# A change to a kernel

A Trainium2 kernel in Tile. Each change is traced through the code before it is run; then its result is given, and at the end why.

## The inputs

From the reference program:

~~~python
D_MODEL = 1024
BATCH = 1
SEQ = 512
DEPTH = 1
D_FOURIER = D_MODEL // 2
FOURIER_GROUPS = 4
D_SSM = D_MODEL // 2
SSM_GROUP = 16
SSM_GROUPS = D_SSM // SSM_GROUP
SSM_STATE = 64
N_DIRECTIONS = 2
DT_MIN = 1e-3
DT_MAX = 1e-1
N_BRANCHES = 2
D_IN = D_FOURIER + D_SSM + N_BRANCHES * D_MODEL
N_EXPERTS = 16
D_EXPERT = 2816
EC_CAPACITY = 2
PLE_DIM = 256
RMS_EPS = 1e-6
kernel_name = 'hybrid_fourier_s5_expert_choice_block'
_drawn_inputs = setup_inputs
def setup_inputs(seed: int = 0) -> dict:
    key = jax.random.key(seed)
    ks = jax.random.split(key, 24)
    def nrm(k, shape, scale):
        return jax.random.normal(k, shape, jnp.float32) * scale
    L = DEPTH
    G, N = SSM_GROUPS, SSM_STATE
    return {
        'x': nrm(ks[0], (BATCH, SEQ, D_MODEL), 1.0),
        'p': nrm(ks[1], (DEPTH, BATCH, SEQ, PLE_DIM), 1.0),
        'g_mix': 1.0 + nrm(ks[2], (L, D_MODEL), 0.01),
        'w_in': nrm(ks[3], (L, D_MODEL, D_IN), D_MODEL ** -0.5),
        'w_fourier': nrm(ks[4], (L, D_FOURIER, D_MODEL), D_FOURIER ** -0.5),
        'ssm_a_re': -0.5 + nrm(ks[5], (L, N_DIRECTIONS, G, N), 0.01),
        'ssm_a_im': math.pi * jnp.arange(N, dtype=jnp.float32) + nrm(ks[6], (L, N_DIRECTIONS, G, N), 0.01),
        'ssm_log_dt': jax.random.uniform(ks[7], (L, N_DIRECTIONS, G), jnp.float32,
                                         math.log(DT_MIN), math.log(DT_MAX)),
        'ssm_b_re': nrm(ks[8], (L, N_DIRECTIONS, G, N, SSM_GROUP), (2 * SSM_GROUP) ** -0.5),
        'ssm_b_im': nrm(ks[9], (L, N_DIRECTIONS, G, N, SSM_GROUP), (2 * SSM_GROUP) ** -0.5),
        'ssm_c_re': nrm(ks[10], (L, N_DIRECTIONS, G, SSM_GROUP, N), SSM_STATE ** -0.5),
        'ssm_c_im': nrm(ks[11], (L, N_DIRECTIONS, G, SSM_GROUP, N), SSM_STATE ** -0.5),
        'ssm_d': nrm(ks[12], (L, D_SSM), 1.0),
        'w_glu': nrm(ks[13], (L, D_SSM, 2 * D_MODEL), D_SSM ** -0.5),
        'w_out': nrm(ks[14], (L, D_MODEL, D_MODEL), D_MODEL ** -0.5),
        'g_ffn': 1.0 + nrm(ks[15], (L, D_MODEL), 0.01),
        'w_router': nrm(ks[16], (L, D_MODEL, N_EXPERTS), D_MODEL ** -0.5),
        'w_exp_gate': nrm(ks[17], (L, N_EXPERTS, D_MODEL, D_EXPERT), D_MODEL ** -0.5),
        'w_exp_up': nrm(ks[18], (L, N_EXPERTS, D_MODEL, D_EXPERT), D_MODEL ** -0.5),
        'w_exp_down': nrm(ks[19], (L, N_EXPERTS, D_EXPERT, D_MODEL), D_EXPERT ** -0.5),
        'g_ple': 1.0 + nrm(ks[20], (L, D_MODEL), 0.01),
        'w_ple_gate': nrm(ks[21], (L, D_MODEL, D_MODEL), D_MODEL ** -0.5),
        'w_ple_proj': nrm(ks[22], (L, PLE_DIM, D_MODEL), PLE_DIM ** -0.5),
        'g_final': 1.0 + nrm(ks[23], (D_MODEL,), 0.01),
    }
def setup_inputs(seed=0):
    import zlib
    import numpy as np
    out = dict(_drawn_inputs(seed))
    spreads = {}
    factors = {'g_mix': 7.202,
     'ssm_a_re': 27.376,
     'ssm_b_re': 3.505,
     'ssm_b_im': 3.344,
     'ssm_c_re': 3.53,
     'ssm_c_im': 3.298,
     'g_ffn': 6.582,
     'g_ple': 64.0,
     'g_final': 33.876,
     'w_ple_gate': 3.059}
    for name, (base, spread) in spreads.items():
        noise = np.random.default_rng([zlib.crc32(name.encode()), seed]).standard_normal(out[name].shape)
        drawn = base * np.exp(spread * noise) if base else spread * noise
        out[name] = __import__('jax').numpy.asarray(drawn.astype(out[name].dtype))
    for name, factor in factors.items():
        out[name] = (out[name] * factor).astype(out[name].dtype)
    return out
~~~

## The kernel

This version passes the check below. Parts that the changes do not touch are left out, as marked.

~~~python
import math
from contextlib import ExitStack, contextmanager
import numpy as np
import concourse.bass as bass
import concourse.tile as tile
from concourse import mybir
from concourse._compat import with_exitstack
F32 = mybir.dt.float32
F32R = mybir.dt.float32r
BF16 = mybir.dt.bfloat16
I32 = mybir.dt.int32
AF = mybir.ActivationFunctionType
OP = mybir.AluOpType
AX = mybir.AxisListType
PSUM = bass.MemoryType.PSUM
DRAM = bass.MemoryType.DRAM
SEQ = 512
D = 1024
DIN = 3072
# ... lines 20 to 25 stand in the diff
def token_of():
    part = np.arange(128)
    return (8 * (part % 64) + 4 * (part // 64))[:, None] + np.arange(4)[None, :]
def fourier_positions():
    c = np.arange(64)
    pos = [8 * c[:32], 8 * c[:32] + 4]
    for t in (1, 2, 3):
        pos.append(8 * c + t)
    pos.append(np.array([256]))
    return np.concatenate(pos)
def host_constants():
    tok = token_of()
    k = fourier_positions()
    ang = 2.0 * np.pi * ((tok[:, :, None] * k[None, None, :]) % SEQ) / SEQ
    seq = np.concatenate([np.cos(ang), np.sin(ang[:, :, 1:256])], axis=2)
    ch = np.arange(128)
    a2 = 2.0 * np.pi * ((ch[:, None] * ch[None, :]) % 128) / 128
    chan = np.concatenate([np.cos(a2), np.sin(a2)], axis=1) / 128.0
    cols = tok.T.reshape(-1)
    before = tok[:, :, None] > cols[None, None, :]
    slot = np.tile(np.arange(64), (128, 2))
    return {
        "seq_table": seq.astype(np.float32),
# ... lines 49 to 54 stand in the diff
def exp_sin_cos_coefficients():
    h = np.linspace(1e-3, np.pi / 2, 4001)
    xs = h * h
    s = np.polynomial.polynomial.polyfit(xs, (np.sin(h) / h - 1.0) / xs, 5, w=xs)
    c = np.polynomial.polynomial.polyfit(xs, (np.cos(h) - 1.0 + xs / 2) / (xs * xs), 4, w=xs * xs)
    return list(s), list(c)
SIN_C, COS_C = exp_sin_cos_coefficients()
MAGIC = 12582912.0
LOG2E = 1.4426950408889634
LN2_HI = 0.693359375
LN2_LO = -2.12194440054690583e-4
TWO_PI = 2.0 * math.pi
PI_1 = 6.28125
PI_2 = float(np.float32(1.9353071795864769e-3).view(np.int32) & ~0xFFF) and float(
    np.int32(np.float32(1.9353071795864769e-3).view(np.int32) & ~0xFFF).view(np.float32))
PI_3 = TWO_PI - PI_1 - PI_2
def dap(t, off, ap):
    return bass.AP(tensor=t.tensor, offset=t.offset + off, ap=[list(a) for a in ap])
def bview(a, dims):
    return bass.AP(tensor=a.tensor, offset=a.offset, ap=[list(a.ap[0])] + [list(d) for d in dims])
@with_exitstack
def block_kernel(ctx, tc, ins, cst, out, n_exp=NE, dbg=None, upto="end"):
    nc = tc.nc
    V, S, T, Q, GP = nc.vector, nc.scalar, nc.tensor, nc.sync, nc.gpsimd
    dbg = dbg or {}
    def dump(name, ap, idx=None):
        if name in dbg:
# ... lines 82 to 93 stand in the diff
                kw["bufs"] = bufs
# ... lines 95 to 100 stand in the diff
        old = tc.cur_priority
        tc.cur_priority = lanes.get(base, base)
        yield
        lanes[base] = tc.cur_priority
        tc.cur_priority = old
    URGENT, MAIN, BACK = 10000, 1000000, 2000000
    PREP = MAIN + 30
    tc.cur_priority = MAIN
# ... lines 109 to 115 stand in the diff
    GP.memset(mhalf, -0.5)
    warm = ctile([P, 1], "warm")
    S.activation(warm, mhalf, AF.Square)
    ident = ctile([P, P], "ident")
    def split(src, hi, lo):
        S.copy(hi, src)
        V.tensor_tensor(lo, src, hi.bitcast(F32), OP.subtract)
    def mm3(ps, lh, ll, rh, rl, first, last):
        T.matmul(ps, lh, rh, start=first, stop=False)
        T.matmul(ps, lh, rl, start=False, stop=False)
        T.matmul(ps, ll, rh, start=False, stop=last)
    wpool = Scope("wpool")
    def wchunk(parts, a, n):
        uid[0] += 1
        raw = wpool([P, 1024], f"raw{uid[0]}", bufs=3, tag="raw")
        hl = wpool([P, 2, 1024], f"hl{uid[0]}", F32R, bufs=2, tag="hl")
        rv = raw[:, :a * n].rearrange("p (a n) -> p a n", a=a)
        for c0, cols, ap in parts:
            Q.dma_start(rv[:, :, c0:c0 + cols] if cols != n else rv, ap)
        hi, lo = hl[:, 0, :a * n], hl[:, 1, :a * n]
        split(raw[:, :a * n], hi, lo)
        return (hi.rearrange("p (a n) -> p a n", a=a), lo.rearrange("p (a n) -> p a n", a=a))
    x = ins["x"]
    def load_x(dst, b, halves=(0, 1)):
        for h in halves:
            Q.dma_start(dst[64 * h:64 * h + 64, :], dap(x, (4 * h + b) * D, [[8 * D, 64], [1, D]]))
    def rms_small(pool, ss, name):
        v = pool(list(ss.shape), name + "v")
        V.tensor_scalar(v, ss, D * EPS, None, OP.add)
        r = pool(list(ss.shape), name + "r")
        GP.tensor_tensor(r, v, bview(mhalf[:], [[0, ss.shape[1]]]), OP.pow)
        return r
    gates = Scope("gates")
    fpool = Scope("fpool")
# ... lines 150 to 163 left out
    with lane(PREP):
# ... lines 165 to 199 left out
        def exp_exact(dst, src, name):
            xc, kf, r, pl = (s32(name + z, tag="e" + z) for z in "xkrp")
# ... lines 202 to 214 left out
        zr, zi, er = s32("zr"), s32("zi"), s32("er")
# ... lines 216 to 261 left out
        def cmul(orr, oi, ar, ai, br, bi, shape, neg_bi=False):
# ... lines 263 to 265 left out
            kw = dict(zip("abc", shape))
            kw.pop("abc"[len(shape) - 1])
            ta = ctmp([P, 512], f"ta{uid[0]}", tag="ta")[:, :n].rearrange(pat, **kw)
            tb = ctmp([P, 512], f"tb{uid[0]}", tag="tb")[:, :n].rearrange(pat, **kw)
# ... lines 270 to 272 left out
            ta = ctmp([P, 512], f"tc{uid[0]}", tag="ta")[:, :n].rearrange(pat, **kw)
            tb = ctmp([P, 512], f"td{uid[0]}", tag="tb")[:, :n].rearrange(pat, **kw)
# ... lines 275 to 282 left out
        PG, PH = sp([P, 2, 8, G], "PG"), sp([P, 2, 8, G], "PH")
# ... lines 284 to 306 left out
        junk = xs([P, D], f"junk{b}", tag="junk")
        ss = xs([P, 1], f"ss{b}")
        S.activation(junk, xt[b], AF.Square, accum_out=ss)
# ... lines 310 to 323 left out
        wh, wl = wchunk([(0, P, dap(w_in, c0, [[DIN, P], [P * DIN, 8], [1, P]]))], 8, P)
        ps = bank()
        for db in range(8):
# ... lines 327 to 329 left out
        ps = zblock(512 + j * P)
# ... lines 331 to 340 left out
        raw = wpool([P, 1024], f"seqraw{i}", tag="raw", bufs=3)
# ... lines 342 to 353 left out
    for k in range(8):
        g0 = 4 * k
        gT = gt([P, 2, 4, P], f"gT{k}", tag="gT")
# ... lines 357 to 361 left out
        with lane(URGENT):
# ... lines 363 to 380 left out
            src = ps[:].rearrange("p (r g c) -> p r g c", r=2, g=4)
# ... lines 382 to 389 left out
        for g0 in range(0, G, 4):
# ... lines 391 to 405 left out
    tg = gates([P, 16, 512], "tg")
    for j in range(16):
        ps = zblock(1024 + j * P)
# ... lines 409 to 411 left out
    pss = [bank() for _ in range(4)]
    for i in range(4):
        wh, wl = wchunk([(0, 512, dap(w_in, 2 * i * P * DIN, [[DIN, P], [P * DIN, 2], [1, 512]]))], 2, 512)
        for b in range(4):
            for j in range(2):
                db = 2 * i + j
                bs = slice(b * P, (b + 1) * P)
# ... lines 419 to 422 left out
    four = Scope("four")
    def four1(g):
        ps = bank()
# ... lines 426 to 433 left out
    for g in range(4):
# ... lines 435 to 437 left out
        pp, pq = bank(), bank()
# ... lines 439 to 443 left out
        ft = four([P, 512], f"ft{g}", tag="ft", bufs=1)
# ... lines 445 to 459 left out
    for i in range(4):
        wh, wl = wchunk([(0, 256, dap(w_f, 256 * i, [[D, P], [P * D, 4], [1, 256]]))], 4, 256)
# ... lines 462 to 470 left out
    with lane(URGENT):
# ... lines 472 to 481 left out
        eye = rt([P, 16], "eye")
# ... lines 483 to 485 left out
        for qb in range(4):
            ps = bank("s")
            for qi in range(2):
                c0 = qi * 240
# ... lines 490 to 513 left out
        ypool = Scope("ypool")
# ... lines 515 to 520 left out
        for r in range(2):
            S.copy(SP_[:64, r, :, 1:64], st[:64, 0:63, r].rearrange("p c g -> p g c"))
            V.tensor_copy(SP_[64:, r, :, 0:63], st[64:, 62::-1, r].rearrange("p c g -> p g c"))
        for pb in range(2):
            Y = yp2([P, 8, 8, 16], f"Y{pb}", tag="Y", bufs=2)
            for qh in range(2):
                ps = bank("s")
                for qi in range(4):
                    q = 8 * pb + 4 * qh + qi
                    cc = slice(qi * P, qi * P + P)
                    for n in range(3):
                        for hf in range(2):
# ... lines 533 to 535 left out
                            T.matmul(ps[64 * hf:64 * hf + 64, cc], lh, rh, start=n == 0, stop=n == 2)
                S.copy(Y[:, :, 4 * qh:4 * qh + 4].rearrange("p t q o -> p q t o"),
                       ps[:].rearrange("p (q t o) -> p q t o", q=4, t=8))
            for hh in range(2):
                ps = bank("s")
                for b in range(4):
                    T.transpose(ps[:, b * P:b * P + P], Y[:, 4 * hh + b].rearrange("p q o -> p (q o)"), ident)
                yg = yp2([P, 2, 4, 64], f"yg{pb}{hh}", tag="yg", bufs=2)
                S.activation(yg[:].rearrange("p h b c -> p b h c"), ps[:].rearrange("p (b h c) -> p b h c", b=4, h=2),
                             AF.Gelu_apprx_tanh)
                for hf in range(2):
                    k = 2 * hf + pb
                    sl = [t[:, k].rearrange("p (b h c) -> p b h c", b=4, h=2)[:, :, hh] for t in (yH, yL)]
                    if "yg" in dbg:
                        dump("yg", yg[:, hf], (k, slice(None), hh))
                    split(yg[:, hf], sl[0], sl[1])
    yp2.close()
    tmp_.close()
    cp.close()
# ... lines 555 to 582 stand in the diff
                        for w, nm in ((wg_, "g"), (wu_, "u")):
                            yield (e, nm, u, i), dap(w, e * D * FE + 2 * i * P * FE + f0,
                                                     [[FE, P], [P * FE, 2], [1, 2 * n2]]), 2 * n2
                else:
# ... lines 587 to 612 stand in the diff
                         for h in range(2)], 4, 256)
        pv, pg_ = bank(), bank()
        for h, ps in ((1, pg_), (0, pv)):
# ... lines 616 to 622 stand in the diff
        V.tensor_tensor(ta, ta, tg[:, j], OP.add)
# ... lines 624 to 828 stand in the diff
        "w_exp_down", "g_ple", "w_ple_gate", "w_ple_proj", "g_final"]
def kernel(**inputs):
    import concourse.bacc as _bacc
    from concourse.bass_utils import run_bass_kernel_spmd as _run
    nc = _bacc.Bacc("TRN2", target_bir_lowering=False, num_devices=1)
    arrays, ins, cst = {}, {}, {}
    for name in _INS:
        a = np.ascontiguousarray(inputs[name])
        arrays[f"in_{name}_dram"] = a
        ins[name] = nc.dram_tensor(f"in_{name}_dram", a.shape, mybir.dt.from_np(a.dtype), kind="ExternalInput").ap()
    for name, a in host_constants().items():
        arrays[f"const_{name}_dram"] = a
        cst[name] = nc.dram_tensor(f"const_{name}_dram", a.shape, mybir.dt.from_np(a.dtype),
                                   kind="ExternalInput").ap()
    out = nc.dram_tensor("out_0_dram", (1, SEQ, D), F32, kind="ExternalOutput").ap()
    with tile.TileContext(nc) as tc:
        block_kernel(tc, ins, cst, out)
    r = _run(nc, [arrays], core_ids=[0])
    return r.results[0]["out_0_dram"]
~~~

## The check

Each version is built for the chip and then run in the instruction-level simulator with its race detector on. The run must end, and the outputs must be finite and agree with the reference within bounds. A version can fail by a data race, a semaphore race, a deadlock, NaN or inf, wrong values, a read of memory that it has not written, or a refusal by the build. The simulator fills memory that was never written with NaN and refuses most reads of bytes that still belong to an earlier tile. Tile gives a tile its slot at its first write; tiles of one tag take their slots in the order in which the code first writes them, while other ready work may be reordered; a deadlock over slots is found when the kernel is built. The race detector takes semaphore waits and drains, with what follows from them, as order. Queue order serves between TensorE's matmuls and transposes, except in the row-tile case below; on another engine it does not order a compute instruction's write after an earlier compute instruction's read, whatever the distance. It also counts as data races, when nothing orders them, two engines on one PSUM bank and 32-partition quadrant, reads included; two matmuls from different row tiles of one tiling mode into one bank and quadrant; and two Pool instructions in which different Q7 cores both read or both write the same 16 partitions, the cores being counted from each operand's start partition. A wait on an engine's compute instruction covers its earlier compute instructions. Most reads of SBUF or PSUM bytes last written under another tensor's name are refused, padding included.

## Change 1, to the kernel above

~~~diff
--- before.py
+++ after.py
@@ -20,6 +20,8 @@
 G = 32
 NST = 64
 NE = 16
+REDO = 7
+SLACK = 1.2
 FE = 2816
 EPS = 1e-6
 P = 128
@@ -49,6 +51,10 @@
         "chan_table": chan.astype(np.float32),
         "before": before.astype(np.float32),
         "slot": slot.astype(np.float32),
+        "row2": (2 * tok[:, :, None]).astype(np.float32),
+        "half": (np.arange(128) // 64).astype(np.float32)[:, None],
+        "pair": np.tile(np.eye(64, dtype=np.float32), (2, 2)),
+        "four": np.tile(np.eye(32, 16, dtype=np.float32), (4, 1)),
         "ident": np.eye(128, dtype=np.float32),
         "eye16": np.tile(np.eye(16, dtype=np.float32), (8, 1)),
     }
@@ -82,12 +88,13 @@
             d = dbg[name]
             Q.dma_start(d if idx is None else d[idx], ap)
     const = ctx.enter_context(tc.tile_pool(name="const", bufs=1))
-    psum = ctx.enter_context(tc.tile_pool(name="psum", bufs=4, space=PSUM))
     dram = ctx.enter_context(tc.tile_pool(name="dram", bufs=1, space=DRAM))
     class Scope:
-        def __init__(self, name, side="left", bufs=1):
+        def __init__(self, name, side="left", bufs=1, **kw):
+            if not kw:
+                kw["side"] = side
             self.es = ExitStack()
-            self.p = self.es.enter_context(tc.tile_pool(name=name, bufs=bufs, side=side))
+            self.p = self.es.enter_context(tc.tile_pool(name=name, bufs=bufs, **kw))
         def __call__(self, shape, name, dt=F32, bufs=None, tag=None):
             kw = {}
             if bufs is not None:
@@ -95,6 +102,7 @@
             return self.p.tile(list(shape), dt, name=name, tag=tag or name, **kw)
         def close(self):
             self.es.close()
+    psum = Scope("psum", bufs=4, space=PSUM)
     lanes = {}
     @contextmanager
     def lane(base):
@@ -109,7 +117,7 @@
     uid = [0]
     def bank(tag="m"):
         uid[0] += 1
-        return psum.tile([P, 512], F32, name=f"ps{tag}{uid[0]}", tag="ps" + tag)
+        return psum([P, 512], f"ps{tag}{uid[0]}", tag="ps" + tag)
     def ctile(shape, name, dt=F32):
         return const.tile(list(shape), dt, name=name, tag=name)
     mhalf = ctile([P, 1], "mhalf")
@@ -555,28 +563,30 @@
     su.close()
     sp.close()
     if upto == "y":
-        for s in (ypool, gates, wpool):
+        for s in (ypool, gates, wpool, psum):
             s.close()
         return
     res = Scope("res", side="right")
     xr = res([P, 4, D], "xr")
-    RA, RB = 8, 6
-    ring_a = Scope("ring_a", side="right", bufs=RA)
-    ring_b = []
-    seq = [0]
-    def load_tile(ap, n):
-        i = seq[0]
-        seq[0] += 1
-        s = i % (RA + RB) if ring_b or i < RA else None
-        pool = ring_a if s < RA else ring_b[0]
-        t = pool([P, 2, D], f"w{i}", tag="w")
-        Q.dma_start(t[:, :, :n], ap)
-        return t
+    ring = Scope("ring", side="right")
+    free = [(ring, f"w{i}") for i in range(14)]
     UNITS = ((0, 512), (1024, 512), (2048, 384))
+    NB = max(n_exp - REDO, 1)
     wg_, wu_, wd_ = ins["w_exp_gate"], ins["w_exp_up"], ins["w_exp_down"]
+    def rows(w, k0):
+        return dap(w, k0 * P * D, [[D, P], [P * D, 2], [1, D]])
     def weight_stream():
         for e in range(n_exp):
             for kind, u in (("gu", 0), ("gu", 1), ("d", 0), ("gu", 2), ("d", 1), ("d", 2)):
+                if e == NB - 1 and (kind, u) == ("d", 1):
+                    for key in (("p", 0), ("sel", 0), ("fin", 0)):
+                        yield key, None, 0
+                    yield ("pp", 0), rows(ins["w_ple_proj"], 0), D
+                if e == NB and (kind, u) == ("gu", 1):
+                    for key in (("all", 0),):
+                        yield key, None, 0
+                    for i in range(4):
+                        yield ("pg", i), rows(ins["w_ple_gate"], 2 * i), D
                 f0, n2 = UNITS[u]
                 if kind == "gu":
                     for i in range(4):
@@ -587,26 +597,38 @@
                     for j in range(n2 // P):
                         yield (e, "d", u, j), dap(wd_, e * FE * D + (f0 + j * P) * D,
                                                   [[D, P], [n2 * D, 2], [1, D]]), D
-        for i in range(4):
-            yield ("pg", i), dap(ins["w_ple_gate"], 2 * i * P * D, [[D, P], [P * D, 2], [1, D]]), D
-        yield ("pp", 0), dap(ins["w_ple_proj"], 0, [[D, P], [P * D, 2], [1, D]]), D
     stream = weight_stream()
-    wt = {}
+    wt, home, on_take = {}, {}, {}
+    def prefetch(n=1):
+        for _ in range(n):
+            if not free:
+                return
+            item = next(stream, None)
+            if item is None:
+                return
+            key, ap, cols = item
+            t = take(key)
+            if ap is not None:
+                Q.dma_start(t[:, :, :cols], ap)
+            elif key in on_take:
+                on_take[key](t)
+    def take(key):
+        pool, tag = home[key] = free.pop(0)
+        uid[0] += 1
+        t = pool([P, 2, D], f"w{uid[0]}", F32R if tag == "hl" else F32, tag=tag, bufs=2 if tag == "hl" else 1)
+        wt[key] = t[:].bitcast(F32) if tag == "hl" else t[:]
+        return wt[key]
     def get_w(key):
-        while key not in wt:
-            k, ap, n = next(stream)
-            wt[k] = load_tile(ap, n)
-        return wt.pop(key)
-    def prefetch(n):
-        for _ in range(n):
-            try:
-                k, ap, m = next(stream)
-            except StopIteration:
-                return
-            wt[k] = load_tile(ap, m)
-    mpool = Scope("mpool")
-    mH = mpool([P, 8, 512], "mH", F32R)
-    mL = mpool([P, 8, 512], "mL", F32R)
+        return wt[key]
+    def done(key):
+        free.append(home.pop(key))
+        del wt[key]
+        prefetch()
+    mixed = []
+    for i in range(4):
+        t = take(("m", i)).bitcast(F32R).rearrange("p a (s n) -> p a s n", s=2)
+        mixed += [(t[:, a, 0], t[:, a, 1]) for a in range(2)]
+    wide = take(("wide", 0))
     w_glu = ins["w_glu"]
     for j in range(8):
         wh, wl = wchunk([(128 * h, P, dap(w_glu, j * P + D * h, [[2 * D, P], [P * 2 * D, 4], [1, P]]))
@@ -616,7 +638,8 @@
             cs_ = slice(h * P, h * P + P)
             for k in range(4):
                 mm3(ps, wh[:, k, cs_], wl[:, k, cs_], yH[:, k], yL[:, k], k == 0, k == 3)
-        ta = mpool([P, 512], f"mta{j}", tag="mta", bufs=2)
+        mh, ml = mixed[j]
+        ta = ml.bitcast(F32)
         S.activation(ta, pg_, AF.Tanh, scale=0.5)
         V.scalar_tensor_tensor(ta, ta, 1.0, pv, OP.add, OP.mult)
         V.scalar_tensor_tensor(ta, tg[:, 8 + j], 1.0, ta, OP.add, OP.mult)
@@ -624,205 +647,480 @@
         load_x(xr[:, j // 2], j // 2, (j % 2,))
         prefetch(1)
         dump("m", ta, j)
-        split(ta, mH[:, j], mL[:, j])
+        split(ta, mh, ml)
+    ypool.close()
+    gates.close()
+    ex = Scope("ex")
+    aff = ex([P, 4, 17], "aff")
     w_out = ins["w_out"]
+    def ordered():
+        return tc.manual_schedule(engines={mybir.EngineType.PE})
+    def rstd(pool, ss, c, name, bufs=4):
+        v = pool([P, 1], name + "v", tag="rsv", bufs=bufs)
+        V.tensor_scalar(v, ss, c / D, c * EPS, OP.mult, OP.add)
+        r = pool([P, 1], name + "r", tag="rsr", bufs=bufs)
+        GP.tensor_tensor(r, v, mhalf, OP.pow)
+        return r
+    g16 = ex([16, P], "g16")
+    gT = ex([P, 16], "gT")
+    wr = ex([P, 8, 32], "wr")
+    affT = ex([16, 512], "affT")
+    hs = ex([P, 4, D], "hs")
+    before = ex([P, 4, 512], "before", BF16)
+    slot = ex([P, P], "slot")
+    Q.dma_start(g16[0:8], dap(ins["g_ffn"], 0, [[P, 8], [1, P]]))
+    Q.dma_start(g16[8:16], dap(ins["g_ple"], 0, [[P, 8], [1, P]]))
+    V.memset(wr, 0.0)
+    Q.dma_start(wr[:, :, :16], dap(ins["w_router"], 0, [[16, P], [16 * P, 8], [1, 16]]))
+    four = ex([P, 16], "four")
+    Q.dma_start(four, cst["four"])
+    Q.dma_start(slot, cst["slot"])
+    Q.dma_start(aff[:, :, 16:17], cst["row2"])
+    GP.dma_start(before, cst["before"])
+    def junk(n):
+        uid[0] += 1
+        return ex([P, 1024], f"junk{uid[0]}", BF16, tag="junk", bufs=1)[:, :n]
     pss = [[bank("ms"[h]) for h in range(2)] for _ in range(4)]
-    for k in range(8):
-        wh, wl = wchunk([(0, D, dap(w_out, k * P * D, [[D, P], [P * D, 1], [1, D]]))], 1, D)
+    def wout(k, b, wh, wl):
         for h in (1, 0):
-            for b in range(4):
-                hs_ = slice(512 * h, 512 * h + 512)
-                bs = slice(b * P, b * P + P)
-                mm3(pss[b][h], mH[:, k, bs], mL[:, k, bs], wh[:, 0, hs_], wl[:, 0, hs_], k == 0, k == 7)
+            hs_ = slice(512 * h, 512 * h + 512)
+            bs = slice(b * P, b * P + P)
+            mm3(pss[b][h], mixed[k][0][:, bs], mixed[k][1][:, bs], wh[:, 0, hs_], wl[:, 0, hs_], k == 0, k == 7)
+    def wout_chunk(k):
+        return wchunk([(0, D, dap(w_out, k * P * D, [[D, P], [P * D, 1], [1, D]]))], 1, D)
+    banks = {}
+    def route1(b):
+        xb = xr[:, b]
+        for h in (1, 0):
+            hs_ = slice(512 * h, 512 * h + 512)
+            V.scalar_tensor_tensor(xb[:, hs_], pss[b][h], 0.25, xb[:, hs_], OP.mult, OP.add)
+        ss = ex([P, 1], f"rss{b}", tag="rss", bufs=4)
+        S.activation(junk(D), xb, AF.Square, accum_out=ss)
+        r = rstd(ex, ss, 1.0, f"rr{b}")
+        xT = wide[:, b % 2].rearrange("p (a n) -> p a n", a=8)
+        pb = [bank("m"), bank("s")]
+        for j in (1, 0):
+            for q in range(4):
+                db = 4 * j + q
+                T.transpose(pb[j][:, q * P:(q + 1) * P], xb[:, db * P:(db + 1) * P], ident)
+            (V.tensor_copy if j else S.copy)(xT[:, 4 * j:4 * j + 4].rearrange("p a n -> p (a n)"), pb[j])
+        banks[b] = (pb, xT, r)
+    def route2(b):
+        pb, xT, r = banks[b]
+        for j in (1, 0):
+            for i in range(4):
+                T.matmul(pb[1][32 * i:32 * i + 32, :P], wr[:, 4 * j + i], xT[:, 4 * j + i], start=j == 1, stop=j == 0,
+                         tile_position=(0, 32 * i))
+        lt = ex([P, P], f"lt{b}", tag="lt", bufs=2)
+        V.tensor_copy(lt, pb[1][:, :P])
+        banks[b] += (lt,)
+    def route3(b):
+        pb, xT, r, lt = banks[b]
+        pl = pb[0][:, :16]
+        T.matmul(pl, lt, four, start=True, stop=True)
+        mx = ex([P, 1], f"mx{b}", tag="mx", bufs=4)
+        V.tensor_reduce(mx, pl, AX.X, OP.max)
+        V.scalar_tensor_tensor(mx, mx, -1.0, r, OP.mult, OP.mult)
+        sm = ex([P, 1], f"sm{b}", tag="sm", bufs=4)
+        S.activation(aff[:, b, :16], pl, AF.Exp, bias=mx, scale=r, accum_out=sm)
+        V.reciprocal(sm, sm)
+        V.tensor_scalar(aff[:, b, :16], aff[:, b, :16], sm, None, OP.mult)
+    def route4(b):
+        pt = banks[b][0][1][:16, P:2 * P]
+        T.transpose(pt, aff[:, b, :16], ident)
+        V.tensor_copy(affT[:, b * P:(b + 1) * P], pt)
+    def first_row(b):
+        ps, c0 = (row_a, b * P) if b < 3 else (row_b, 0)
+        T.matmul(ps[:, c0:c0 + P], bview(ident[0:16, 0:1], [[0, P]]), affT[:, b * P:(b + 1) * P], start=True, stop=True)
+    def count(rk, row, b, e, c0, c1, copy=None):
+        V.tensor_scalar(junk(c1 - c0), row, aff[:, b, e:e + 1], None, OP.is_gt, OP.add, accum_out=rk[:, 0:1])
+        eng, row, dump_ = (V, row, junk(c1 - c0)) if copy is None else (GP, copy[:, c0:c1], eq[:, c0:c1])
+        eng.scalar_tensor_tensor(dump_, row, aff[:, b, e:e + 1], before[:, b, c0:c1], OP.is_equal, OP.mult,
+                                 accum_out=rk[:, 1:2])
+    ps = bank()
+    T.transpose(ps[:, :16], g16, ident[:16, :16])
+    V.tensor_copy(gT, ps[:, :16])
+    V.tensor_tensor(wr[:, :, :16], wr[:, :, :16], bview(gT[:, 0:8], [[1, 8], [0, 16]]), OP.mult)
+    S.activation(warm, mixed[7][0][:, 0:1].bitcast(F32), AF.Exp, scale=0.0)
+    for k in range(6):
+        wh, wl = wout_chunk(k)
+        for b in range(4):
+            wout(k, b, wh, wl)
+        if k % 2:
+            done(("m", k // 2))
+    c6, c7 = wout_chunk(6), wout_chunk(7)
+    OHS = {0: ex([P, 4, P], "oh0", tag="oh", bufs=2)}
+    rk = ex([P, 4, 4], "rk_first")
+    row_s = ex([P, 512], "row_first", tag="ht", bufs=2)
+    eq = ex([P, 1024], "eq_first", BF16, tag="xg", bufs=1)
+    def normal(b):
+        S.mul(hs[:, b], xr[:, b], banks[b][2])
+    if 1:
+        wout(6, 0, *c6)
+        wout(7, 0, *c7)
+        wout(6, 1, *c6)
+        wout(7, 1, *c7)
+        route1(0)
+        wout(6, 2, *c6)
+        wout(7, 2, *c7)
+        route2(0)
+        route1(1)
+        wout(6, 3, *c6)
+        route3(0)
+        route2(1)
+        wout(7, 3, *c7)
+        route4(0)
+        normal(0)
+        route3(1)
+        route1(2)
+        row_a = bank("m")
+        first_row(0)
+        route1(3)
+        route4(1)
+        normal(1)
+        route2(2)
+        row_b = bank("m")
+        first_row(1)
+        route3(2)
+        route2(3)
+        route4(2)
+        route3(3)
+        first_row(2)
+        S.copy(row_s[:, 0:384], row_a[:, 0:384])
+        for b in range(3):
+            count(rk[:, b, 0:2], row_a[:, 0:384], b, 0, 0, 384, row_s)
+        route4(3)
+        first_row(3)
+    S.copy(row_s[:, 384:512], row_b[:, 0:P])
     for b in range(4):
-        for h in range(2):
-            hs_ = slice(512 * h, 512 * h + 512)
-            V.scalar_tensor_tensor(xr[:, b, hs_], pss[b][h], 0.25, xr[:, b, hs_], OP.mult, OP.add)
+        count(rk[:, b, 2:4], row_b[:, 0:P], b, 0, 384, 512, row_s)
+        if b == 3:
+            count(rk[:, b, 0:2], row_a[:, 0:384], b, 0, 0, 384, row_s)
+        rs = ex([P, 1], f"rks{b}", tag="rks", bufs=4)
+        V.tensor_reduce(rs, rk[:, b], AX.X, OP.add)
+        V.tensor_scalar(OHS[0][:, b], slot, rs, None, OP.is_equal)
+    normal(2)
+    normal(3)
     dump("x1", xr)
-    for s in (mpool, ypool, gates, wpool):
-        s.close()
+    dump("aff", aff[:, :, :16])
     if upto == "x1":
-        for s in (ring_a, res):
+        for s in (ex, wpool, ring, res, psum):
             s.close()
         return
-    ex = Scope("ex")
-    ring_b.append(Scope("ring_b", bufs=RB))
-    prefetch(RB)
-    hs = ex([P, 4, D], "hs")
-    g16 = ex([16, P], "g16")
-    Q.dma_start(g16[0:8], dap(ins["g_ffn"], 0, [[P, 8], [1, P]]))
-    Q.dma_start(g16[8:16], dap(ins["g_ple"], 0, [[P, 8], [1, P]]))
-    before = ex([P, 4, 512], "before", BF16)
-    GP.dma_start(before, cst["before"])
-    slot = ex([P, P], "slot")
-    Q.dma_start(slot, cst["slot"])
-    gfB = ex([P, D], "gfB")
-    Q.dma_start(gfB, dap(ins["g_final"], 0, [[0, P], [1, D]]))
-    wr = ex([P, 8, 16], "wr")
-    Q.dma_start(wr, dap(ins["w_router"], 0, [[16, P], [16 * P, 8], [1, 16]]))
-    ps = bank()
-    T.transpose(ps[:, :16], g16, ident[:16, :16])
-    gT = ex([P, 16], "gT")
-    V.tensor_copy(gT, ps[:, :16])
-    V.tensor_tensor(wr, wr, bview(gT[:, 0:8], [[1, 8], [0, 16]]), OP.mult)
-    aff = ex([P, 4, 16], "aff")
-    affT = ex([16, 512], "affT")
-    psT = bank()
-    for b in range(4):
-        xb = xr[:, b]
-        junk = ex([P, D], f"jk{b}", tag="jk", bufs=1)
-        ss = ex([P, 1], f"rss{b}", tag="rss", bufs=2)
-        S.activation(junk, xb, AF.Square, accum_out=ss)
-        r = rms_small(ex, ss, f"rr{b}")
-        V.tensor_scalar(r, r, 32.0, None, OP.mult)
-        V.tensor_scalar(hs[:, b], xb, r, None, OP.mult)
-        xT = ex([P, 8, P], f"xT{b}", tag="xT", bufs=2)
-        for j in range(2):
-            ps = bank()
-            for q in range(4):
-                db = 4 * j + q
-                T.transpose(ps[:, q * P:(q + 1) * P], xb[:, db * P:(db + 1) * P], ident)
-            (S.copy if j else V.tensor_copy)(xT[:, 4 * j:4 * j + 4].rearrange("p a n -> p (a n)"), ps)
-        pl = bank()
-        for db in range(8):
-            T.matmul(pl[:, :16], xT[:, db], wr[:, db], start=db == 0, stop=db == 7)
-        mx = ex([P, 1], f"mx{b}", tag="mx", bufs=2)
-        V.tensor_reduce(mx, pl[:, :16], AX.X, OP.max)
-        V.scalar_tensor_tensor(mx, mx, -1.0, r, OP.mult, OP.mult)
-        sm = ex([P, 1], f"sm{b}", tag="sm", bufs=2)
-        S.activation(aff[:, b], pl[:, :16], AF.Exp, bias=mx, scale=r, accum_out=sm)
-        V.reciprocal(sm, sm)
-        V.tensor_scalar(aff[:, b], aff[:, b], sm, None, OP.mult)
-        T.transpose(psT[:16, b * P:(b + 1) * P], aff[:, b], ident)
-    V.tensor_copy(affT, psT[:16])
-    dump("aff", aff)
-    for e in range(n_exp):
-        ps = bank()
-        T.matmul(ps, bview(ident[0:16, e:e + 1], [[0, P]]), affT, start=True, stop=True)
-        rk = ex([P, 2, 4], f"rk{e}", tag="rk", bufs=2)
-        oh = ex([P, 4, P], f"oh{e}", tag="oh", bufs=2)
-        for b in range(4):
-            jk = ex([P, 512], f"rj{e}_{b}", tag="rj", bufs=2)
-            V.tensor_scalar(jk, ps, aff[:, b, e:e + 1], None, OP.is_gt, OP.add, accum_out=rk[:, 0, b:b + 1])
-            jk = ex([P, 512], f"rq{e}_{b}", tag="rj", bufs=2)
-            V.scalar_tensor_tensor(jk, ps, aff[:, b, e:e + 1], before[:, b], OP.is_equal, OP.mult,
-                                   accum_out=rk[:, 1, b:b + 1])
-        V.tensor_tensor(rk[:, 0], rk[:, 0], rk[:, 1], OP.add)
-        for b in range(4):
-            V.tensor_scalar(oh[:, b], slot, rk[:, 0, b:b + 1], None, OP.is_equal)
-        ps = bank()
+    XGT = {}
+    def tb():
+        return bank("s")
+    def select(e, src, dst):
+        ps = tb()
         for b in range(4):
             for h in range(2):
-                T.matmul(ps[64 * h:64 * h + 64], oh[:, b, 0:64], hs[:, b, 512 * h:512 * h + 512],
+                T.matmul(ps[64 * h:64 * h + 64], OHS[e][:, b, 0:64], src[:, b, 512 * h:512 * h + 512],
                          start=b == 0, stop=b == 3)
+            if b < 3:
+                yield 0.9
+        S.copy(dst, ps)
+        yield 0.9
+    def turned(xT, ps, g0):
+        V.tensor_tensor(xT, ps[:].rearrange("p (j h s) -> p j h s", j=4, h=2),
+                        bview(gT[:, g0:g0 + 8], [[1, 4], [4, 2], [0, 64]]), OP.mult)
+    def gather(e):
         xg = ex([P, 512], f"xg{e}", tag="xg", bufs=1)
-        S.copy(xg, ps)
-        ps = bank()
+        yield from select(e, hs, xg)
+        ps = tb()
         for j in range(4):
             T.transpose(ps[:, j * P:(j + 1) * P], xg[:, j * P:(j + 1) * P], ident)
-        xgT = ex([P, 4, 2, 64], f"xgT{e}", tag="xgT", bufs=2)
-        V.tensor_tensor(xgT, ps[:].rearrange("p (j h s) -> p j h s", j=4, h=2),
-                        bview(gT[:, 0:8], [[1, 4], [4, 2], [0, 64]]), OP.mult)
-        ps = bank()
+        XGT[e] = ex([P, 4, 2, 64], f"xgT{e}", tag="xgT", bufs=2)
+        turned(XGT[e], ps, 0)
+        yield 0.5
+    for _ in gather(0):
+        pass
+    psum.close()
+    psum = Scope("psx", bufs=1, space=PSUM)
+    def xbank(tag, n):
+        uid[0] += 1
+        return psum([P, 512], f"px{uid[0]}", tag="p" + tag, bufs=n)
+    def tb():
+        return xbank("t", 3)
+    free.extend([(wpool, "hl")] * 2)
+    done(("m", 3))
+    done(("wide", 0))
+    prefetch(2)
+    raw = [wpool([P, 1024], f"xraw{i}", F32R if i < 2 else F32, tag="raw", bufs=3) for i in range(3)]
+    yhl, oT, hids = (t[:].rearrange("p (a n) -> p a n", a=2) for t in raw)
+    V.memset(oT.bitcast(F32), 0.0)
+    IDX, PY = {}, {}
+    def rank(e):
+        ps = tb()
+        T.matmul(ps, bview(ident[0:16, e:e + 1], [[0, P]]), affT, start=True, stop=True)
+        oh = OHS[e] = ex([P, 4, P], f"oh{e}", tag="oh", bufs=2)
         for b in range(4):
-            T.transpose(ps[:, b * P:(b + 1) * P], oh[:, b], ident)
-        ohT = ex([P, 512], f"ohT{e}", tag="ohT", bufs=2)
-        S.copy(ohT, ps)
-        hidT = ex([P, 11, P], f"hidT{e}", tag="hidT", bufs=2)
-        py = [bank(), bank()]
-        def gate_up(u):
-            f0, n2 = UNITS[u]
-            pg, pu = bank(), bank()
-            for i in range(4):
-                for nm, pp in (("g", pg), ("u", pu)):
-                    w = get_w((e, nm, u, i))
-                    for a in range(2):
-                        db = 2 * i + a
-                        for h in range(2):
-                            T.matmul(pp[64 * h:64 * h + 64, :n2], xgT[:, db % 4, db // 4],
-                                     w[:, a, h * n2:h * n2 + n2], start=db == 0, stop=db == 7)
-            t = ex([P, 512], f"ht{e}_{u}", tag="ht", bufs=1)
-            S.activation(t[:, :n2], pg[:, :n2], AF.Tanh, scale=0.5)
-            V.scalar_tensor_tensor(t[:, :n2], t[:, :n2], 1.0, pg[:, :n2], OP.add, OP.mult)
-            hid = ex([P, 512], f"hid{e}_{u}", tag="hid", bufs=1)
-            V.scalar_tensor_tensor(hid[:, :n2], t[:, :n2], 0.5, pu[:, :n2], OP.mult, OP.mult)
-            ps = bank()
-            nb = n2 // P
-            for j in range(nb):
-                T.transpose(ps[:, j * P:(j + 1) * P], hid[:, j * P:(j + 1) * P], ident)
-            S.copy(hidT[:, 4 * u:4 * u + nb].rearrange("p a n -> p (a n)"), ps[:, :n2])
-        def down(u):
-            f0, n2 = UNITS[u]
-            nb = n2 // P
-            for j in range(nb):
-                w = get_w((e, "d", u, j))
+            rk = ex([P, 2], f"rk{e}_{b}", tag="rk", bufs=4)
+            count(rk, ps, b, e, 0, 512)
+            V.tensor_tensor(rk[:, 0:1], rk[:, 0:1], rk[:, 1:2], OP.add)
+            V.tensor_scalar(oh[:, b], slot, rk[:, 0:1], None, OP.is_equal)
+        yield 0.9
+    def onehot_t(e):
+        ps = tb()
+        for b in range(4):
+            T.transpose(ps[:, b * P:(b + 1) * P], OHS[e][:, b], ident)
+        S.copy(oT[0:64, 0], ps[0:64])
+        S.copy(oT[64:128, 1], ps[64:128])
+        yield 0.5
+    HID = {}
+    def gate_up(e, u):
+        f0, n2 = UNITS[u]
+        pg, pu = xbank("g", 4), xbank("g", 4)
+        for i in range(4):
+            for nm, pp in (("g", pg), ("u", pu)):
+                w = get_w((e, nm, u, i))
+                for a in range(2):
+                    db = 2 * i + a
+                    for h in range(2):
+                        T.matmul(pp[64 * h:64 * h + 64, :n2], XGT[e][:, db % 4, db // 4],
+                                 w[:, a, h * n2:h * n2 + n2], start=db == 0, stop=db == 7)
+                done((e, nm, u, i))
+            yield 2
+        t = ex([P, 512], f"ht{e}_{u}", tag="ht", bufs=2)
+        S.activation(t[:, :n2], pg[:, :n2], AF.Tanh, scale=0.5)
+        V.scalar_tensor_tensor(t[:, :n2], t[:, :n2], 1.0, pg[:, :n2], OP.add, OP.mult)
+        hid = hids[:, u % 2]
+        V.scalar_tensor_tensor(hid[:, :n2], t[:, :n2], 0.5, pu[:, :n2], OP.mult, OP.mult)
+        HID[u] = hid
+    HT = {}
+    def turn_hidden(e, u):
+        n2 = UNITS[u][1]
+        nb = n2 // P
+        ps = tb()
+        for j in range(nb):
+            T.transpose(ps[:, j * P:(j + 1) * P], HID[u][:, j * P:(j + 1) * P], ident)
+        hT = HT[u] = ex([P, 4, P], f"hT{e}_{u}", tag="hT", bufs=2)
+        S.copy(hT[:, :nb].rearrange("p a n -> p (a n)"), ps[:, :n2])
+    def down(e, u):
+        nb = UNITS[u][1] // P
+        hT = HT[u]
+        if u == 0:
+            PY[e] = xbank("y", 1)
+        for j in range(nb):
+            w = get_w((e, "d", u, j))
+            for h in range(2):
                 for dh in range(2):
-                    for h in range(2):
-                        T.matmul(py[dh][64 * h:64 * h + 64], hidT[:, 4 * u + j, 64 * h:64 * h + 64],
-                                 w[:, h, 512 * dh:512 * dh + 512],
-                                 start=u == 0 and j == 0, stop=u == 2 and j == nb - 1)
-        gate_up(0)
-        gate_up(1)
-        down(0)
-        gate_up(2)
-        down(1)
-        down(2)
-        ysb = ex([P, D], f"y{e}", tag="y", bufs=1)
-        S.copy(ysb[:, 0:512], py[0])
-        V.tensor_copy(ysb[:, 512:1024], py[1])
+                    T.matmul(PY[e][64 * dh:64 * dh + 64], hT[:, j, 64 * h:64 * h + 64],
+                             w[:, h, 512 * dh:512 * dh + 512],
+                             start=u == 0 and j == 0 and h == 0, stop=u == 2 and j == nb - 1 and h == 1)
+            done((e, "d", u, j))
+            yield 1
+    def scatter(e):
         for b in range(4):
             for dh in range(2):
-                ps = bank()
+                ps = tb()
                 hs_ = slice(512 * dh, 512 * dh + 512)
-                T.matmul(ps, ohT[:, b * P:(b + 1) * P], ysb[:, hs_], start=True, stop=True)
+                for i in range(2):
+                    T.matmul(ps, oT[:, dh, b * P:(b + 1) * P], yhl[:, i], start=i == 0, stop=i == 1)
                 V.scalar_tensor_tensor(xr[:, b, hs_], ps, aff[:, b, e:e + 1], xr[:, b, hs_], OP.mult, OP.add)
-    dump("x2", xr)
-    pt = ex([P, 4, 256], "pt", tag="xT", bufs=2)
-    for h in range(2):
-        Q.dma_start(pt[64 * h:64 * h + 64], dap(ins["p"], 4 * h * 256, [[8 * 256, 64], [256, 4], [1, 256]]))
-    pT = ex([P, 2, 512], "pT", tag="xT", bufs=2)
-    for k in range(2):
-        ps = bank()
-        for b in range(4):
-            T.transpose(ps[:, b * P:(b + 1) * P], pt[:, b, k * P:(k + 1) * P], ident)
-        S.copy(pT[:, k], ps)
-    wpg = [get_w(("pg", i)) for i in range(4)]
-    wpp = get_w(("pp", 0))
-    for b in range(4):
+                yield 0.45
+        if e >= NB:
+            background.append(redo_finish(e))
+        if 0 <= e - NB + 1 < 4:
+            background.append(finish_block(e - NB + 1))
+    out2 = dap(out, 0, [[512, 2 * SEQ], [1, 512]])
+    def fin(c0, c1):
+        return get_w(("fin", 0)).rearrange("p a n -> p (a n)")[:, c0:c1]
+    def g_all():
+        return fin(0, D)
+    def g_sel():
+        return fin(D, D + 512)
+    def pair():
+        return fin(D + 512, D + 640)
+    def p_sel():
+        return fin(D + 640, D + 768)
+    def half():
+        return fin(D + 768, D + 769)
+    def p_rows():
+        return get_w(("p", 0))[:, 0].rearrange("p (b n) -> p b n", b=4)
+    def p_turned():
+        return get_w(("p", 0))[:, 1].rearrange("p (k n) -> p k n", k=2)
+    def x_sel(e):
+        return get_w(("sel", 0))[:, e % 2, 0:512]
+    def e_sel(e):
+        return get_w(("sel", 0))[:, e % 2, 512:1024]
+    def load_p(t):
+        for h in range(2):
+            hp = slice(64 * h, 64 * h + 64)
+            Q.dma_start(p_rows()[hp], dap(ins["p"], 4 * h * 256, [[8 * 256, 64], [256, 4], [1, 256]]))
+    def load_fin(t):
+        for h in range(2):
+            hp = slice(64 * h, 64 * h + 64)
+            Q.dma_start(g_sel()[hp], dap(ins["g_final"], 512 * h, [[0, 64], [1, 512]]))
+        Q.dma_start(g_all(), dap(ins["g_final"], 0, [[0, P], [1, D]]))
+        Q.dma_start(pair(), cst["pair"])
+        Q.dma_start(half(), cst["half"])
+    on_take[("p", 0)] = load_p
+    on_take[("fin", 0)] = load_fin
+    def turn_p():
+        for k in range(2):
+            ps = tb()
+            for b in range(4):
+                T.transpose(ps[:, b * P:(b + 1) * P], p_rows()[:, b, k * P:(k + 1) * P], ident)
+            S.copy(p_turned()[:, k], ps)
+            yield 0.5
+    def finish_block(b):
         xb = xr[:, b]
-        junk = ex([P, D], f"fjk{b}", tag="jk", bufs=1)
-        ss = ex([P, 1], f"fss{b}", tag="rss", bufs=2)
-        S.activation(junk, xb, AF.Square, accum_out=ss)
-        r = rms_small(ex, ss, f"fr{b}")
-        V.tensor_scalar(r, r, 16.0, None, OP.mult)
-        xT = hs[:, b].rearrange("p (a n) -> p a n", a=8)
+        xT = get_w(("all", 0))[:, 0].rearrange("p (a n) -> p a n", a=8)
+        o = get_w(("all", 0))[:, 1]
+        ss = ex([P, 1], f"fss{b}", tag="rss", bufs=4)
+        S.activation(junk(D), xb, AF.Square, accum_out=ss)
         for j in range(2):
-            ps = bank()
+            ps = tb()
             for q in range(4):
                 db = 4 * j + q
                 T.transpose(ps[:, q * P:(q + 1) * P], xb[:, db * P:(db + 1) * P], ident)
             V.tensor_tensor(xT[:, 4 * j:4 * j + 4], ps[:].rearrange("p (a n) -> p a n", a=4),
                             bview(gT[:, 8 + 4 * j:12 + 4 * j], [[1, 4], [0, P]]), OP.mult)
+            yield 0.5
+        r = rstd(ex, ss, 4.0, f"fr{b}")
         for dh in range(2):
             hs_ = slice(512 * dh, 512 * dh + 512)
-            pg, pe = bank(), bank()
+            pe = tb()
             for k in range(2):
-                T.matmul(pe, pT[:, k, b * P:(b + 1) * P], wpp[:, k, hs_], start=k == 0, stop=k == 1)
+                T.matmul(pe, p_turned()[:, k, b * P:(b + 1) * P], get_w(("pp", 0))[:, k, hs_],
+                         start=k == 0, stop=k == 1)
+            t0 = ex([P, 512], f"fe{b}{dh}", tag="dt", bufs=1)
+            S.mul(t0, pe, 0.5)
+            yield 1.8
+            pg = tb()
             for db in range(8):
-                T.matmul(pg, xT[:, db], wpg[db // 2][:, db % 2, hs_], start=db == 0, stop=db == 7)
-            t = ex([P, 512], f"ft{b}{dh}", tag="ht", bufs=1)
+                T.matmul(pg, xT[:, db], get_w(("pg", db // 2))[:, db % 2, hs_], start=db == 0, stop=db == 7)
+                if db < 7:
+                    yield 0.9
+            t = ex([P, 512], f"ft{b}{dh}", tag="ht", bufs=2)
             S.activation(t, pg, AF.Tanh, scale=r)
-            V.scalar_tensor_tensor(t, t, 1.0, pe, OP.add, OP.mult)
-            V.scalar_tensor_tensor(xb[:, hs_], t, 0.5, xb[:, hs_], OP.mult, OP.add)
-        ss = ex([P, 1], f"gss{b}", tag="rss", bufs=2)
-        junk = ex([P, D], f"gjk{b}", tag="jk", bufs=1)
-        S.activation(junk, xb, AF.Square, accum_out=ss)
-        r = rms_small(ex, ss, f"gr{b}")
-        V.tensor_scalar(r, r, 32.0, None, OP.mult)
-        V.scalar_tensor_tensor(xb, xb, r, gfB, OP.mult, OP.mult)
+            V.scalar_tensor_tensor(t, t, 1.0, t0, OP.add, OP.mult)
+            V.tensor_tensor(o[:, hs_], t, xb[:, hs_], OP.add)
+            yield 0.9
+        ss = ex([P, 1], f"gss{b}", tag="rss", bufs=4)
+        S.activation(junk(D), o, AF.Square, accum_out=ss)
+        r = rstd(ex, ss, 1.0, f"gr{b}")
+        V.scalar_tensor_tensor(o, o, r, g_all(), OP.mult, OP.mult)
         for h in range(2):
-            Q.dma_start(dap(out, (4 * h + b) * D, [[8 * D, 64], [1, D]]), xb[64 * h:64 * h + 64])
-    for s in (ring_b[0], ex, ring_a, res):
+            GP.dma_start(dap(out, (4 * h + b) * D, [[8 * D, 64], [1, D]]), o[64 * h:64 * h + 64])
+    def redo_rows(e):
+        while e - 2 in pending:
+            yield step(background)
+        pending.add(e)
+        yield from select(e, xr, x_sel(e))
+        ps = tb()
+        for k in range(2):
+            for b in range(4):
+                T.matmul(ps[:, k * 64:k * 64 + 64], p_rows()[:, b, k * P:(k + 1) * P], OHS[e][:, b, 0:64],
+                         start=b == 0, stop=b == 3)
+        for b in range(4):
+            T.matmul(ps[:, 128:130], OHS[e][:, b], aff[:, b, e:17:16 - e], start=b == 0, stop=b == 3)
+        iv, ix = IDX[e] = ex([P, 2], f"iv{e}", tag="iv", bufs=2), ex([P, 1], f"ix{e}", I32, tag="ix", bufs=2)
+        V.tensor_copy(iv, ps[:, 128:130])
+        V.tensor_scalar(ix, iv[:, 1:2], half(), 1023.0, OP.add, OP.min)
+        S.copy(p_sel(), ps[:, :128])
+        yield 1.2
+        ps = tb()
+        for k in range(2):
+            for dh in range(2):
+                T.matmul(ps[64 * dh:64 * dh + 64], p_sel()[:, 64 * k:64 * k + 64],
+                         get_w(("pp", 0))[:, k, 512 * dh:512 * dh + 512], start=k == 0, stop=k == 1)
+        S.mul(e_sel(e), ps, 0.5)
+        yield 1.8
+    def redo_add(e):
+        V.scalar_tensor_tensor(x_sel(e), PY[e], IDX[e][0][:, 0:1], x_sel(e), OP.mult, OP.add)
+    def redo_finish(e):
+        x_ = x_sel(e)
+        ss = ex([P, 1], f"dss{e}", tag="dss", bufs=2)
+        S.activation(junk(512), x_, AF.Square, accum_out=ss)
+        ps = tb()
+        for j in range(4):
+            T.transpose(ps[:, j * P:(j + 1) * P], x_[:, j * P:(j + 1) * P], ident)
+        xT = ex([P, 4, 2, 64], f"xT{e}", tag="dxT", bufs=1)
+        turned(xT, ps, 8)
+        yield 0.5
+        pg, pr = tb(), tb()
+        for db in range(8):
+            for dh in range(2):
+                T.matmul(pg[64 * dh:64 * dh + 64], xT[:, db % 4, db // 4],
+                         get_w(("pg", db // 2))[:, db % 2, 512 * dh:512 * dh + 512], start=db == 0, stop=db == 7)
+            if db == 0:
+                T.matmul(pr[:, :1], pair(), ss, start=True, stop=True)
+                r = rstd(ex, pr[:, :1], 4.0, f"dr{e}")
+            if db < 7:
+                yield 0.9
+        t = ex([P, 512], f"dt{e}", tag="dt", bufs=1)
+        S.activation(t, pg, AF.Tanh, scale=r)
+        V.scalar_tensor_tensor(t, t, 1.0, e_sel(e), OP.add, OP.mult)
+        V.tensor_tensor(x_, x_, t, OP.add)
+        ss = ex([P, 1], f"es{e}", tag="dss", bufs=2)
+        S.activation(junk(512), x_, AF.Square, accum_out=ss)
+        yield 2.0
+        pr = tb()
+        T.matmul(pr[:, :1], pair(), ss, start=True, stop=True)
+        r = rstd(ex, pr[:, :1], 1.0, f"er{e}")
+        V.scalar_tensor_tensor(t, x_, r, g_sel(), OP.mult, OP.mult)
+        GP.indirect_dma_start(out=out2, out_offset=bass.IndirectOffsetOnAxis(ap=IDX[e][1][:, :1], axis=0),
+                              in_=t, in_offset=None)
+        pending.discard(e)
+        yield 0.2
+    foreground, background, pending = [], [], set()
+    budget = [0.0]
+    def step(queue):
+        while queue:
+            t = next(queue[0], None)
+            if t is not None:
+                return t
+            queue.pop(0)
+        return None
+    def spend(n):
+        budget[0] = min(budget[0] + SLACK * n, 2.0)
+        while budget[0] > 0:
+            t = step(foreground)
+            if t is None:
+                t = step(background)
+            if t is None:
+                return
+            budget[0] -= t
+    def flush(queue):
+        while step(queue) is not None:
+            pass
+    def main(gen, *at):
+        for i, n in enumerate(gen):
+            if at and at[0] == i:
+                at[1](*at[2:])
+            spend(n)
+    with ordered():
+        for e in range(n_exp):
+            if e == NB:
+                foreground.append(turn_p())
+            main(gate_up(e, 0))
+            flush(foreground)
+            if e:
+                foreground.append(scatter(e - 1))
+            if e + 1 < n_exp:
+                foreground.append(rank(e + 1))
+                foreground.append(onehot_t(e))
+            if e >= NB:
+                foreground.append(redo_rows(e))
+            if e + 1 < n_exp:
+                foreground.append(gather(e + 1))
+            main(gate_up(e, 1), 1, turn_hidden, e, 0)
+            main(down(e, 0))
+            main(gate_up(e, 2), 1, turn_hidden, e, 1)
+            main(down(e, 1), 1, turn_hidden, e, 2)
+            flush(foreground)
+            main(down(e, 2))
+            if e >= NB:
+                redo_add(e)
+            if e + 1 < n_exp:
+                S.copy(yhl[:, 0], PY[e])
+                V.tensor_tensor(yhl[:, 1], PY[e], yhl[:, 0].bitcast(F32), OP.subtract)
+        flush(background)
+        background.append(redo_finish(n_exp - 1))
+        flush(background)
+    psum.close()
+    for s in (ex, wpool, ring, res):
         s.close()
 _INS = ["x", "p", "g_mix", "w_in", "w_fourier", "ssm_a_re", "ssm_a_im", "ssm_log_dt", "ssm_b_re", "ssm_b_im",
         "ssm_c_re", "ssm_c_im", "ssm_d", "w_glu", "w_out", "g_ffn", "w_router", "w_exp_gate", "w_exp_up",
~~~

### Trace

1. The diff, hunk by hunk.
- Constants `REDO = 7`, `SLACK = 1.2`, so `NB = 9`.
- New host tables `row2`, `half`, `pair`, `four`.
- `psum` becomes a `Scope`, closed mid-kernel and reopened as `psx`.
- The two weight rings become one pool `ring`: tags `w0`..`w13`, `bufs=1`, a `free` list, plus two `hl` entries of `wpool`.
- `mH`, `mL`, `ta` move into ring tiles; `ta` aliases `ml`.
- Routing is split into `route1`..`route4`, `first_row`, `count`, interleaved with `wout`; PSUM tags `psm`, `pss`.
- Experts run as generators on tags `pg` (4), `pt` (3), `py` (1). `yhl` and `oT` are `F32R`, `hids` is `F32`, all in tag `raw`.
- The final stage becomes `finish_block` plus `redo_*`, with an indirect DMA to `out`.

2. Ring start. `take` gives `w0`..`w3` to the `m` keys and `w4` to `wide`; eight `prefetch(1)` take `w5`..`w12`. Each tile is 8 KiB per partition. `ta` is written by the Tanh first; `split` reads it into `hi`, then `lo = src - hi` runs in place with equal patterns. `mm3` reads `ml` as `F32R`; its last writer is the `F32R` output of `split`, so the dtype matches.

3. Banks, tags `psm` and `pss`, four slots each. `wout` with k = 0 first writes all eight `pss[b][h]`, filling every slot; the `gT` bank was read out before. `route1(0)` reads `pss[0]` and frees one slot per tag; `pb(0)` takes them. `pb(0)[0]` dies in `route3(0)`, `pb(0)[1]` in `route4(0)`.
- `pb(1)` takes the slots of `pss[1]`; `pb(2)` has those of `pss[2]`.
- `row_a` finds an `m` slot from `pb(0)[0]`; `pb(3)` follows `pss[3]`; `row_b` is first written in `first_row(3)`, after `pb(1)[0]` died in `route3(1)`.
Every allocation has an earlier release, so no slot cycle forms here.

4. `route2`. Four column groups share one bank, each 32 partitions at `32*i`, so each `start=True` clears its own quadrant only. `wr` columns 16..31 are zeroed by `V.memset(wr, 0.0)`. `four` is `eye(32,16)` tiled to [128,16] and sums the four partials. `route4` writes columns 128..255 after `lt` has been copied from columns 0..127. `first_row` writes disjoint columns with single matmuls. These values are right.

5. `count` in the first ranking. The calls `count(rk[:, b, 0:2], row_a[:, 0:384], b, 0, 0, 384, row_s)` pass `copy`, so `eng` is `GP`. The instruction becomes `GP.scalar_tensor_tensor(eq[:, 0:384], row_s[:, 0:384], aff[:, b, 0:1], before[:, b, 0:384], OP.is_equal, OP.mult, accum_out=rk[:, 1:2])`.
- Is an operand in PSUM? No: `row_s` is the SBUF copy, `aff`, `before`, `eq`, `rk` are SBUF.
- Are the bytes written first? `S.copy(row_s[:, 0:384], ...)` and `S.copy(row_s[:, 384:512], ...)` precede their calls; `eq` is only written.
- Do Q7 cores cross? All operands start at partition 0 over 128 partitions, so each core keeps its 16.
- Is the fused op with an accumulator output legal on GpSimd? The Trainium skill, "Advanced Engine Details and Errata", names a per-partition accumulator for the Vector engine. For GpSimd the Trainium skill does not say. The removed code issued this op on `V` only. The question stays open as a refusal risk, with eight such instructions.

6. The `gather(0)` before `psum.close()` uses the first `tb`, tag `pss`, whose four `pb(b)[1]` are dead after `route4(3)`. `xg0` shares tag `xg`, one slot, with `eq`; the last `count` releases it. After the close, 4 + 3 + 1 = 8 banks fill `psx` exactly.

7. `V.memset(oT.bitcast(F32), 0.0)` and the scatter. `onehot_t` writes `oT[0:64, 0]` and `oT[64:128, 1]`; the other halves keep zeros. `PY[e]` holds output half `dh` on partitions `64*dh`, and `slot` repeats 0..63 twice, so `oT[:, dh]` picks the right half. One-hot entries are exact in `F32R`. The zero halves read by an `F32R` matmul come from an `F32` memset; zero is exact, and whether the build accepts that producer the Trainium skill does not say.

8. Order of `oT` and `yhl`. At expert e the foreground is scatter(e-1), rank(e+1), onehot_t(e), redo_rows(e), gather(e+1). The scatter reads `oT` of e-1 before it is rewritten, and `flush(foreground)` precedes the new `yhl`. `oh` has two slots: `oh(e+1)` replaces `oh(e-1)`, last read during expert e-1. Expert 15 has no scatter; its 64 rows come from `redo_add(15)`.

9. Is `get_w` ever short of a key? After the close, 16 entries circulate and each `done` takes one more. Experts consume keys in stream order. Permanent takes are `p`, `sel`, `fin`, `pp` at e = 8, then `all` and four `pg` at e = 9: nine in all, leaving seven. `finish_block(0)` is queued at the end of scatter(8), during `gate_up(9, 1)`, and `all` and `pg` precede that unit's keys in the stream. The keys exist.

10. Tag `pt`, three slots, with PE in traced order. Across yields `finish_block` or `redo_finish` holds one bank (`pg`); `pr` is read at db = 0. A foreground `select` holds one, and `turn_hidden` takes the third. Tag `ht` users complete without a yield. Tag `dt`: `t0` lives across yields; background generators run one at a time, also when `redo_rows` steps them. No cycle appears.

11. Values of the output. `finish_block(0)` follows scatter(8) but reads `xr[:, 0]` lazily, ending with `xb[:, hs_]`. If scatter(9) lands midway, only tokens chosen by expert 9 are mixed, and `redo_finish(9)` rewrites those rows. It is queued after `finish_block(0)` and before `finish_block(1)`. Blocks 1..3 follow scatters 9..11, and every later expert's rows are redone. `select(e, xr, ...)` follows scatter(e-1). Scales: `rstd(..., 4.0)` gives half the reciprocal root, as the old 16/32 did; `pair` adds both halves. `ix` = 2·token + half, unique, at most 1023.

12. DRAM order. `finish_block` DMAs and the indirect DMAs both write `out`. The "DMA: Bandwidth & Descriptors" page of the Trainium skill states that one queue does not order two DMAs, so correctness rests on Tile's write-after-write waits. `out2` spans the whole tensor, so every pair with an indirect DMA overlaps and should be chained. This is the riskiest access.

13. SBUF space. Ring 112 KiB, `xr` 16, `wpool` 28 give 156 KiB. Before `gates.close()` come `tg` 32 and `yH`/`yL` 16, 204 KiB, against about 208 usable. In bytes 208,896 of about 212,800, leaving about 3,900 for `const` (`ident` 512). The old version held 64 + 32 + 4 in place of 112. Afterwards `ex` is about 16 + 4 + 2 + 2 + 4 + 2 + 4 + 4 + 4 + 2 + 2 + 5 = 51 KiB, about 207 KiB. The remaining allocations lie in lines left out, so the total cannot be closed.

14. Weighing. No slot cycle, unwritten read or value fault follows from the printed lines. The open risks are refusals: the GpSimd accumulator form, the tight space, and the `F32` memset; then the order on `out`, closed by the whole-tensor `out2`. None is shown as certain, so the forecast is a narrow pass, with refusal next.

Verdict before the run: it passes the check (chance of passing: 50 in 100).

### Result

The version was refused by the build.

~~~text
ValueError: I-3461: Engine Pool is invalid for TensorScalarPtr instruction. Must be DVE. A scalar_tensor_tensor runs only on the Vector engine (DVE), and the compiler refuses the program. Use nc.vector.scalar_tensor_tensor
  line 1143, in kernel: block_kernel(tc, ins, cst, out)
  line 791, in block_kernel: count(rk[:, b, 0:2], row_a[:, 0:384], b, 0, 0, 384, row_s)
  line 738, in count: eng.scalar_tensor_tensor(dump_, row, aff[:, b, e:e + 1], before[:, b, c0:c1], OP.is_equal, OP.mult,
~~~

## Trying a fix

Step 5 left this open: in `count`, a given `copy` makes `eng` `GP`, and I-3461 refuses that fused form on Pool at the `row_a` call. All eight calls with `row_s` carry the slip. A repair needs the Vector engine there; mending `count` mends every call.

~~~diff
--- before.py
+++ after.py
@@ -735,7 +735,7 @@
     def count(rk, row, b, e, c0, c1, copy=None):
         V.tensor_scalar(junk(c1 - c0), row, aff[:, b, e:e + 1], None, OP.is_gt, OP.add, accum_out=rk[:, 0:1])
-        eng, row, dump_ = (V, row, junk(c1 - c0)) if copy is None else (GP, copy[:, c0:c1], eq[:, c0:c1])
-        eng.scalar_tensor_tensor(dump_, row, aff[:, b, e:e + 1], before[:, b, c0:c1], OP.is_equal, OP.mult,
-                                 accum_out=rk[:, 1:2])
+        row, dump_ = (row, junk(c1 - c0)) if copy is None else (copy[:, c0:c1], eq[:, c0:c1])
+        V.scalar_tensor_tensor(dump_, row, aff[:, b, e:e + 1], before[:, b, c0:c1], OP.is_equal, OP.mult,
+                               accum_out=rk[:, 1:2])
     ps = bank()
     T.transpose(ps[:, :16], g16, ident[:16, :16])
~~~

The eight tie counts now use the instruction that the old kernel issued on `V`, with the same values; `row_s`, `eq` and their slots stay, so no bytes are added. The first refusal stopped the build early, so later faults may have been hidden: the `F32` memset under an `F32R` matmul, the tight SBUF total, or a slot cycle in the expert phase. A pass is somewhat more likely than not. Chance of passing: 66 in 100.

The patched version was refused by the build.

~~~text
DOES NOT COMPILE: [INTERNAL_ERROR] [NCC_INLA001] Unhandled exception with message: === BIR verification failed ===
Reason: Instruction output is consumed by FP32r matmult I-3052 but is not rounded to FP32r
Instruction: I-2716
Opcode: Activation
Instruction Source: (Activation: I-2716)Source Kernel "kernel:"File "kernel.py",line 643
Output index: 0
Argument AP:
Access Pattern: [[2048,128],[1,512]]
Offset: 512
Memory Location: {w148_2679}@SB<0,98272>(128x8192)#Internal DebugInfo: <w148_2679||[128, 2, 1024]>
[cut]
~~~

### A second try, on top of the first

The first fault is gone; one that it hid now shows. The verifier refuses Activation I-2716: its output feeds FP32r matmult I-3052 and is not rounded. The output, tile `w148`, offset 512, 512 columns, is `ml` of an `m` tile. `ta = ml.bitcast(F32)` makes the Tanh write those bytes as `F32`, and `mm3` reads them as `F32R`. That `split` rewrites them first does not satisfy the verifier; step 2 held only the last writer to count. A repair needs `F32` scratch outside `F32R` operands. `wide` is `F32`, idle until `route1`, and costs no space. The message is cut after one instruction. `V.memset(oT.bitcast(F32), 0.0)` may have the same slip; the patch lets its zeros come through an `F32R` output.

~~~diff
--- before.py
+++ after.py
@@ -640,5 +640,5 @@
                 mm3(ps, wh[:, k, cs_], wl[:, k, cs_], yH[:, k], yL[:, k], k == 0, k == 3)
         mh, ml = mixed[j]
-        ta = ml.bitcast(F32)
+        ta = wide[:, j % 2, 0:512]
         S.activation(ta, pg_, AF.Tanh, scale=0.5)
         V.scalar_tensor_tensor(ta, ta, 1.0, pv, OP.add, OP.mult)
@@ -848,5 +848,6 @@
     raw = [wpool([P, 1024], f"xraw{i}", F32R if i < 2 else F32, tag="raw", bufs=3) for i in range(3)]
     yhl, oT, hids = (t[:].rearrange("p (a n) -> p a n", a=2) for t in raw)
-    V.memset(oT.bitcast(F32), 0.0)
+    V.memset(hids, 0.0)
+    S.copy(oT, hids)
     IDX, PY = {}, {}
     def rank(e):
~~~

Both `mh` and `ml` are now written only by `split` with `F32R` outputs, and `oT` only by copies with such outputs. `wide` is read by `F32` matmuls alone, and its two halves stand in for the old two `mta` slots; `hids` is written anew before its first real use. No space is added. The build got as far as the verifier, so slots and space look settled; further refusals and races stay possible. Chance of passing: 69 in 100.

The patched version passed the check.

The run confirms both repairs together: the scratch in `wide` and the zeros copied into `oT`; it was not run on a chip. The patch cures the faults. The rewrite of the `oT` memset was never tested alone, so its need is not proven. Given up is the Pool share of the first ranking: the eight tie counts run on `V`. With GpSimd gone there, `row_s` and its two `S.copy` calls could likely be dropped.

## Why change 1 failed

The rule comes from the first message: `scalar_tensor_tensor` runs only on the Vector engine, whatever its operands' memory or its `accum_out`. Before the change, the printed lines issued it only as `V.scalar_tensor_tensor`; the calls in `rank`, which pass no `copy`, still do.

The second refusal has its own rule: an instruction such as this Activation, whose output the build takes to feed an `F32R` matmul, must write it rounded to `F32R`; whether a memset must is not settled here. A later rounded rewrite of the same bytes, before the matmul, did not excuse the Tanh. Before the change, `ta` was its own tile, `mta`, of dtype `F32`, while `mL` was a separate `F32R` tile that `split` filled. Merging the two put unrounded writes into a matmul operand.

On a chip. The build refuses this version, so no program exists and nothing reaches a chip.

The trace in hindsight. Step 5 reached the failing instruction, counted its eight issues correctly, and left it: "The question stays open as a refusal risk". It framed the doubt as "the fused op with an accumulator output", whereas the refusal concerns `scalar_tensor_tensor` itself. Step 14 then chose "a narrow pass". The printed code weighed against that: every other printed `scalar_tensor_tensor`, old or new, is on `V`, and the printed GpSimd calls of the kernel before the change are `memset`, `tensor_tensor` and `dma_start`.

Step 2 described the `ta` alias of `ml` and cleared it by "its last writer is the `F32R` output of `split`, so the dtype matches". The values are right, but the build also objects to the earlier `F32` write, so this was a second refusal that the first one hid.

Step 7 asked the right question of `V.memset(oT.bitcast(F32), 0.0)` but did not put it to `ta`. The patched version removes that memset, so no run settles whether it alone would be refused.

Step 13 could not close the SBUF total; the patched version adds no tile and passed, so the space suffices.

To carry over. When a change hands an instruction to another engine through a variable such as `eng`, resolve the engine at each call and check that the instruction exists there, not only that its operands are reachable; `scalar_tensor_tensor` is refused on GpSimd and runs only on the Vector engine. When scratch is merged into an `F32R` matmul operand, check each write to those bytes for rounding, not only the last one.
